# A change to a kernel

A Trainium2 kernel in Tile for eight cores. Each change is traced through the code before it is run; then its result is given, and at the end why.

## The inputs

From the reference program:

~~~python
D_MODEL = 1024
BATCH = 1
SEQ = 512
DEPTH = 2
HEAD_DIM = 64
HEADS_PER_GROUP = 4
GROUP_WIDTH = HEADS_PER_GROUP * HEAD_DIM
N_MIXERS = 4
D_MIX = N_MIXERS * GROUP_WIDTH
MLA_Q_RANK = 192
MLA_KV_RANK = 128
MLA_NOPE_DIM = HEAD_DIM
MLA_ROPE_DIM = 32
MLA_V_DIM = HEAD_DIM
ROPE_THETA = 10000.0
Q_BLOCK = 128
MOBA_BLOCK = 256
MOBA_TOPK = 3
MOBA_Q_CHUNK = 32
CONV_WIDTH = 31
NUM_BUCKETS = 32
MAX_DISTANCE = 1024
NORM_EPS = 1e-6
COLS_MLA = MLA_Q_RANK + MLA_KV_RANK + MLA_ROPE_DIM
COLS_SB = 3 * GROUP_WIDTH
COLS_MOBA = 3 * GROUP_WIDTH
COLS_CONV = 2 * GROUP_WIDTH
COLS_GATE = D_MIX
D_IN_PROJ = COLS_MLA + COLS_SB + COLS_MOBA + COLS_CONV + COLS_GATE
SPLITS = [COLS_MLA, COLS_MLA + COLS_SB, COLS_MLA + COLS_SB + COLS_MOBA,
          COLS_MLA + COLS_SB + COLS_MOBA + COLS_CONV]
kernel_name = "hymba_mla_stickbreak_moba_conformer"
_drawn_inputs = setup_float32
def setup_float32(seed: int = 0) -> dict:
    key = jax.random.key(0)
    ks = jax.random.split(key, 16)
    f32 = jnp.float32
    def nrm(k, shape, fan_in):
        return jax.random.normal(k, shape, f32) * (fan_in ** -0.5)
    def gain(k, shape):
        return 1.0 + 0.05 * jax.random.normal(k, shape, f32)
    return {
        "x": jax.random.normal(ks[0], (BATCH, SEQ, D_MODEL), f32),
        "pre_norm_g": gain(ks[1], (DEPTH, D_MODEL)),
        "w_in": nrm(ks[2], (DEPTH, D_MODEL, D_IN_PROJ), D_MODEL),
        "mla_q_norm_g": gain(ks[3], (DEPTH, MLA_Q_RANK)),
        "mla_w_uq": nrm(ks[4], (DEPTH, MLA_Q_RANK, HEADS_PER_GROUP * (MLA_NOPE_DIM + MLA_ROPE_DIM)), MLA_Q_RANK),
        "mla_kv_norm_g": gain(ks[5], (DEPTH, MLA_KV_RANK)),
        "mla_w_ukv": nrm(ks[6], (DEPTH, MLA_KV_RANK, HEADS_PER_GROUP * (MLA_NOPE_DIM + MLA_V_DIM)), MLA_KV_RANK),
        "rel_bias": 0.2 * jax.random.normal(ks[7], (NUM_BUCKETS, HEADS_PER_GROUP), f32),
        "conv_dw_w": nrm(ks[8], (DEPTH, CONV_WIDTH, GROUP_WIDTH), CONV_WIDTH),
        "conv_dw_b": 0.02 * jax.random.normal(ks[9], (DEPTH, GROUP_WIDTH), f32),
        "conv_ln_g": gain(ks[10], (DEPTH, GROUP_WIDTH)),
        "conv_ln_b": 0.02 * jax.random.normal(ks[11], (DEPTH, GROUP_WIDTH), f32),
        "conv_pw_w": nrm(ks[12], (DEPTH, GROUP_WIDTH, GROUP_WIDTH), GROUP_WIDTH),
        "conv_pw_b": 0.02 * jax.random.normal(ks[13], (DEPTH, GROUP_WIDTH), f32),
        "w_out": nrm(ks[14], (DEPTH, D_MIX, D_MODEL), D_MIX),
        "post_norm_g": gain(ks[15], (DEPTH, D_MODEL)),
    }
def setup_float32(seed=0):
    import zlib
    import numpy as np
    out = dict(_drawn_inputs(seed))
    spreads = {}
    factors = {'mla_q_norm_g': 6.989,
     'mla_kv_norm_g': 3.938,
     'conv_ln_b': 3.807,
     'conv_dw_b': 2.779,
     'conv_pw_b': 3.793}
    for name, (base, spread) in spreads.items():
        noise = np.random.default_rng([zlib.crc32(name.encode()), seed]).standard_normal(out[name].shape)
        drawn = base * np.exp(spread * noise) if base else spread * noise
        out[name] = __import__('jax').numpy.asarray(drawn.astype(out[name].dtype))
    for name, factor in factors.items():
        out[name] = (out[name] * factor).astype(out[name].dtype)
    return out
def setup_inputs():
    return {k: jnp.asarray(v).astype(jnp.bfloat16) for k, v in setup_float32(0).items()}
~~~

## The kernel

This version passes the check below. Parts that the changes do not touch are left out, as marked.

~~~python
import contextlib
import math
import numpy as np
import concourse.bass as bass
from concourse import mybir
BF = mybir.dt.bfloat16
F32 = mybir.dt.float32
F32R = mybir.dt.float32r
ACT = mybir.ActivationFunctionType
OP = mybir.AluOpType
AX = mybir.AxisListType
GROUPS = [list(range(8))]
EPS = 1e-6
WARM0 = 7
NEG = -30000.0
BUCKET_STARTS = [1, 2, 3, 4, 5, 6, 7, 8, 9, 10, 11, 12, 13, 14, 15, 16,
                 21, 27, 35, 46, 59, 77, 99, 128, 166, 216, 280, 363, 470]
def input_shard_spec():
    return {"x": (None, ("core_a", "core_b", "hbm"), None)}
def bf16_array(a):
    import ml_dtypes
    return np.asarray(a, np.float32).astype(ml_dtypes.bfloat16)
def constants():
    p = np.arange(128)
    ident = np.eye(128)
# ... lines 26 to 28 left out
    pair = ((p[:, None] % 64) == (p[None, :] % 64)).astype(np.float32) / 1024.0
# ... lines 30 to 41 left out
    cf = np.zeros((8, 128, 320), np.float32)
# ... lines 43 to 58 left out
def kernel(tc, ins, outs):
# ... lines 60 to 65 left out
    bvec = nc.dram_tensor("bias_vec", [4096], BF)
# ... lines 67 to 69 left out
    thf = tpid % 2
    w_in, w_out = ins["w_in"], ins["w_out"]
    with tc.sbuf_pool(name="sb", bufs=1) as sb, \
            tc.psum_pool(name="ps", bufs=1) as pp, contextlib.ExitStack() as stack:
        def st(name, shape, dt=BF):
            return sb.tile(shape, dt, name=name)
        def tmp(name, shape, dt=BF):
            return sb.tile(shape, dt, name=name, tag=name)
        def bank(b, dt=F32):
            return pp.tile([128, 512 if dt == F32 else 1024], dt, name=f"bank{b}", tag=f"b{b}")
        def order(inst, after, sync=True):
            cls = mybir.DependencyClass.Sync if sync else mybir.DependencyClass.NoSync
            tc.add_manual_dep(inst.ins, after.ins.name,
                              mybir.DependencyInfo(cls, mybir.DependencyReason.DATA), reason="order")
        def load(out, in_, after=None, eng=None):
            d = (eng or nc.sync).dma_start(out=out, in_=in_)
            if after is not None:
                order(d, after)
            return d
        class InOrder:
            def __init__(self, eng):
                self.eng, self.last = eng, None
# ... lines 92 to 96 left out
            def __getattr__(self, name):
                call = getattr(self.eng, name)
                return lambda *a, **k: self.follow(call(*a, **k))
        pe, pool, vec, act = (InOrder(e) for e in (nc.tensor, nc.gpsimd, nc.vector, nc.scalar))
        xb = st("xb", [128, 512])
        for half in range(2):
# ... lines 103 to 105 left out
        ident, pair_b = ip[:, 0:128], ip[:, 128:256]
# ... lines 107 to 113 left out
        cf = st("cf", [128, 320], F32)
        junkw = st("junkw", [128, 512])
        pool.memset(junkw[:], 0.0)
        pair = st("pair", [128, 128], F32)
        vec.tensor_copy(pair[:], pair_b)
        def warm(n):
            w = bank(7)
            for _ in range(n):
                pe.matmul(w[:], junkw[:, 0:128], junkw[:], start=True, stop=True)
        warm(WARM0)
        gpre = st("gpre", [128, 2, 512])
        gpost = st("gpost", [128, 2, 512])
        def load_gain(t, src, l, after=None):
            for half in range(2):
                a = src[l:l + 1, 512 * half:512 * half + 512]
                load(out=t[64 * half:64 * half + 64, l], in_=bass.AP(
                    tensor=a.tensor, offset=a.offset, ap=[[0, 64], [1, 512]]), after=after)
# ... lines 131 to 133 left out
        oh = sb.tile([33, 1024], BF, name="oh", tag="yn")
# ... lines 135 to 142 left out
        def wi(l):
            return w_in[l].rearrange("(c p) n -> p c n", p=128)
        def load_wm(l, after=None):
            wm = wms[l]
            load(out=wm[:, :, 0:352], in_=wi(l)[:, :, 0:352], after=after)
        def swap_wm(l):
            wm = wms[l]
            pool.tensor_copy(wm[:, :, 352:368], wm[:, :, 336:352])
            pool.tensor_copy(wm[:, :, 368:384], wm[:, :, 320:336])
        def load_qkv(l, i, after=None):
            for m in range(2):
                d = load(out=wqkvs[l][:, :, i, m, :],
                         in_=wi(l)[:, :, bass.ds(352 + 768 * m + 256 * i + sh * 64, 64)], after=after)
            return d
        def load_wc(l, after=None):
            for i in range(2):
                d = load(out=wcs[l][:, :, i, :], in_=wi(l)[:, :, bass.ds(1888 + 256 * i + spid * 32, 32)],
                         after=after)
            return d
        def load_wg(l, after=None):
            for m in range(3):
                load(out=wghs[l][:, :, m], in_=wi(l)[:, :, bass.ds(2400 + 256 * m + sh * 64, 64)], after=after)
        def load_wgc(l, after=None):
            load(out=wgcs[l][:], in_=wi(l)[:, :, 3168:3424], after=after)
        def load_wo(l, after=None):
            load(out=wos[l][:, 4:8, :], in_=w_out[l][512:1024].rearrange("(c p) n -> p c n", p=128),
                 after=after)
            for m in range(2):
                d = load(out=wos[l][64 * m:64 * m + 64, 0:4, :],
                         in_=w_out[l][256 * m:256 * m + 256].rearrange("(h d) n -> d h n", d=64),
                         after=after)
            return d
# ... lines 175 to 191 left out
        bv = sb.tile([4, 1024], BF, name="bv", tag="ge")
        hank = st("hank", [128, 2, 512])
        lnp = st("lnp", [128, 2, 2, 2])
        lnpf = st("lnpf", [128, 2, 2, 2], F32)
        wpw = st("wpw", [128, 2, 2, 256])
        pwb = st("pwb", [128, 2, 2])
        def bias_table():
            for i in range(2):
                ps = bank(5 + i)
                pe.matmul(ps[0:4, :], relb[:], oh[:, 512 * i:512 * i + 512], start=True, stop=True)
                (vec.tensor_copy if i else act.copy)(bv[:, 512 * i:512 * i + 512], ps[0:4, :])
        def store_bias(after):
            d = load(out=bvec[:].rearrange("(h n) -> h n", h=4), in_=bv[:])
            order(d, after, sync=False)
        def load_hank():
            for pb in range(4):
                a = bvec[bass.ds(sh * 1024 + 32 + 64 * pb - 32 * shf, 1)]
                load(out=hank[32 * pb:32 * pb + 32], in_=bass.AP(
                    tensor=a.tensor, offset=a.offset, ap=[[1, 32], [256, 2], [1, 512]]))
        def load_mla(after):
            load(out=uqa[:], in_=uq[:, 0:128, bass.ds(sh * 96, 96)].rearrange("l r n -> r l n"), after=after)
            load(out=uqb[:], in_=uq[:, 128:192, bass.ds(sh * 96, 96)].rearrange("l r n -> r l n"), after=after)
            load(out=ukv[:], in_=ins["mla_w_ukv"][:, :, bass.ds(sh * 128, 128)].rearrange("l r n -> r l n"),
                 after=after)
# ... lines 216 to 233 left out
        qpad = [[st(f"qpad{m}", [128, 256]) for m in range(2)]] * 2
        vpad = [[st(f"vpad{m}", [128, 4, 128]) for m in range(2)]] * 2
# ... lines 236 to 239 left out
        ident_r = st("ident_r", [128, 128], F32R)
# ... lines 241 to 245 left out
        wuqa = st("wuqa", [128, 2, 128], F32R)
        wuqb = st("wuqb", [64, 2, 128], F32R)
        wukv = st("wukv", [128, 2, 128], F32R)
        def cast_mla():
            for dst, src in ((wuqa, uqa), (wuqb, uqb)):
                pool.tensor_copy(dst[:, :, 0:96], src[:])
                pool.tensor_copy(dst[:, :, 96:112], src[:, :, 80:96])
                pool.tensor_copy(dst[:, :, 112:128], src[:, :, 64:80])
            pool.tensor_copy(wukv[:], ukv[:])
# ... lines 255 to 263 left out
        diag_left = [list(range(31)), list(range(31))]
        def make_diag(l, eng, n):
            for t in diag_left[l][:n]:
                if eng is act:
                    eng.mul(diag[l][:, t, :], ident, dwts[l][:, t:t + 1])
                else:
                    eng.tensor_scalar(diag[l][:, t, :], ident, dwts[l][:, t:t + 1], None, OP.mult)
            diag_left[l] = diag_left[l][n:]
        epst = st("epst", [128, 1], F32)
        pool.memset(epst[:], EPS)
        def rsqrt(out, in_):
            act.activation(out, in_, ACT.Ln, bias=epst[0:out.shape[0], :])
            act.activation(out, out, ACT.Exp, scale=-0.5)
        def rstd_pair(name, ss):
            ps = bank(3)
            pe.matmul(ps[:, 0:1], pair[:], ss, start=True, stop=True)
            r = tmp(name, [128, 1], F32)
            rsqrt(r[:], ps[:, 0:1])
            return r
        def sum_squares(name, src):
            junk = tmp("sqjunk", [128, 512])
            ss = tmp(name, [128, 1], F32)
            act.activation(junk[:], src, ACT.Square, accum_out=ss[:])
            return ss
# ... lines 288 to 297 left out
        slots = list(cc.sems)
        def broadcast(dst, src, pattern, how):
            recv = slots.pop(0)
            with tc.high_priority():
                inc = cc.remote_dma_broadcast_einops(dst, src, remote_sem=recv, **{how: pattern})
                pool.follow(cc.last_trigger)
                cc.wait_inc(recv, inc, acquire=[dst])
                e = pool.memset(evt[0:1, len(slots):len(slots) + 1], 0.0)
            return e
        stat = st("stat", [128, 4], F32)
        wrow = [4 * (k % 2) + k // 2 for k in range(8)]
        def mm(*a, **k):
            k["skip_group_check"] = True
            return pe.matmul(*a, **k)
        def sig_min(e, v):
            vec.tensor_scalar(e, v, -40.0, None, OP.max)
        def sig_act(e):
            act.activation(e, e, ACT.Exp, scale=-1.0)
            act.activation(e, e, ACT.Ln, bias=1.0)
            act.activation(e, e, ACT.Exp, scale=-1.0)
        def times(out, a, b):
            vec.tensor_tensor(out, a, b, OP.mult)
        xcur = xb[:]
        for l in range(2):
            wm, wqkv, wc, wgh, wgc, wo = wms[l], wqkvs[l], wcs[l], wghs[l], wgcs[l], wos[l]
            if l == 0:
                junk = tmp("sqjunk", [128, 512])
                act.activation(junk[:], xcur, ACT.Square, accum_out=stat[:, 3:4])
                rstd = rstd_pair("prs", stat[:, 3:4])
            h = tmp("h", [128, 512], F32R)
            tp = bank(2)
            hgs = hgs_all[l]
            hts = []
            htl = tmp("htl", [128, 8, 64])
            halves = [slice(256 * i, 256 * i + 256) for i in range(2)]
            for cols in halves:
                vec.scalar_tensor_tensor(h[:, cols], xcur[:, cols], rstd[:], gpre[:, l, cols],
                                               OP.mult, OP.mult)
            for i, cols in enumerate(halves):
                for j in (2 * i, 2 * i + 1):
                    mm(tp[:, 128 * j:128 * j + 128], h[:, 128 * j:128 * j + 128], ident_r[:],
                       start=True, stop=True)
                ht = st(f"ht{l}{i}", [128, 4, 64])
                (act.copy if i else vec.tensor_copy)(
                    ht[:].rearrange("p c r -> p (c r)"), tp[:, cols])
                e_h = broadcast(hgs[i][:], ht[:], "R p c a -> S p c R a", how="repeat")
                hts.append(ht)
            for i in range(2):
                vec.tensor_tensor(
                    htl[:, 4 * i:4 * i + 4].rearrange("p c r -> p (c r)"), tp[:, 256 * i:256 * i + 256],
                    hts[i][:].rearrange("p c r -> p (c r)"), OP.subtract)
            def own(k):
                return hts[k // 4][:, k % 4, :]
            def full(k):
                return hgs[k // 4], k % 4
            if l == 0:
                swap_wm(0)
                taps_table()
                bias_table()
                warm(4)
                store_bias(e_h)
                load_qkv(0, 0, after=e_h)
# ... lines 360 to 365 left out
            else:
                load_qkv(1, 2, after=e_h)
                load_wgc(1, after=e_h)
                load_wg(1, after=e_h)
            lat = bank(6)
            latv = lat[:, 0:192].rearrange("p (s r) -> p s r", s=3)
            for s, pieces in enumerate((((0, 0, 128),), ((0, 128, 192), (64, 320, 384)), ((0, 192, 320),))):
                for k in range(8):
                    for p0, c0, c1 in pieces:
                        p1 = p0 + c1 - c0
                        for n, src in enumerate((own(k), htl[:, k, :])):
                            mm(latv[p0:p1, s, :], wm[:, wrow[k], c0:c1], src,
                               start=k == 0 and n == 0, stop=k == 7 and n == 1, tile_position=(0, p0))
            if l == 0:
                make_diag(0, vec, 12)
                make_diag(1, act, 12)
            warm(2)
            lsq = tmp("lsq", [128, 3, 64])
            act.activation(lsq[:], latv, ACT.Square)
            lst = bank(4)
            mm(lst[:, 0:64], ones[:], lsq[:, 0, :], start=True, stop=False)
            mm(lst[:, 0:64], ones[0:64, :], lsq[0:64, 1, :], start=False, stop=True)
            mm(lst[:, 64:128], ones15[:], lsq[:, 2, :], start=True, stop=True)
            lrs = tmp("lrs", [128, 2, 64], F32)
            lts = st(f"lts{l}", [128, 3, 64], F32R)
            pool.memset(lts[96:128, 1, :].bitcast(F32), 0.0)
            k1 = tmp("k1", [96, 64], F32)
            k2 = tmp("k2", [96, 64], F32)
            vec.tensor_tensor(k1[64:96, :], latv[64:96, 1, :], cf[64:96, 0:64], OP.mult)
            vec.tensor_tensor(k2[64:96, :], latv[96:128, 1, :], cf[96:128, 0:64], OP.mult)
            vec.tensor_tensor(lts[64:96, 1, :], k1[64:96, :], k2[64:96, :], OP.add)
            act.activation(lrs[:].rearrange("p s r -> p (s r)"), lst[:, 0:128], ACT.Ln,
                                 bias=epst[:], scale=1.0 / 192)
            act.activation(lrs[:], lrs[:], ACT.Exp, scale=-0.5)
            for s, n, r in ((0, 128, 0), (1, 64, 0), (2, 128, 1)):
                vec.scalar_tensor_tensor(lts[0:n, s, :], latv[0:n, s, :], glat[0:n, l, s:s + 1],
                                               lrs[0:n, r, :], OP.mult, OP.mult)
            lg = lgs[l]
            e_l = broadcast(lg[:], lts[:], "R p s a -> S p s R a", how="repeat")
            if l == 0:
                load_wgc(0, after=e_l)
                load_wo(0, after=e_l)
                load_gain(gpost, ins["post_norm_g"], 0, e_l)
                load_gain(gpre, ins["pre_norm_g"], 1, e_l)
                load_gain(gpost, ins["post_norm_g"], 1, e_l)
                make_diag(1, act, 15)
                cast_mla()
                make_diag(0, vec, 19)
            else:
                load_wo(1, after=e_l)
            sgo = tmp("sgo", [128, 256])
            sgm = tmp("sgm", [64, 256])
            sgc = tmp("sgc", [128, 128])
            def conv_gate():
                gp = bank(5)
                for o in range(2):
                    for k in range(8):
                        mm(gp[:, 64 * o:64 * o + 64], wgc[:, wrow[k], 128 * o:128 * o + 128], own(k),
                           start=k == 0, stop=k == 7)
                e = tmp("gec", [128, 128], F32)
                sig_min(e[:], gp[:, 0:128])
                sig_act(e[:])
                times(sgc[:], gp[:, 0:128], e[:])
            if l == 1:
                conv_gate()
            kps = bank(2)
            for k in range(8):
                hg, kk = full(k)
                mm(kps[:], wqkv[:, wrow[k], 1].rearrange("p m d -> p (m d)"), hg[:, kk],
                   start=k == 0, stop=k == 7)
            kT = tmp("kT", [128, 512])
            act.copy(kT[:], kps[:])
            qps = bank(3)
            for k in range(8):
                hg, kk = full(k)
                mm(qps[:, 0:256], wqkv[:, wrow[k], 0].rearrange("p m d -> p (m d)"),
                   hg[:, kk, :, bass.ds(thf * 32, 32)], start=k == 0, stop=k == 7)
            act.mul(qpad[0][0][0:64, :], qps[0:64, 0:256], 0.125)
            vec.tensor_scalar(qpad[0][1][64:128, :], qps[64:128, 0:256], 0.125, None, OP.mult)
            def moba_mask(s, t):
                n = 512 if t else 256
                mm(s[:, 0:n], anti, hank[:, 1 - t, 0:n], start=False, stop=True)
            def mla_mask(s, t):
                mm(s[:, 256 * t:256 * t + 256], ident, ml_mask, start=False, stop=True)
            class Softmax:
                def __init__(self, tag, banks):
                    self.tag, self.banks = tag, banks
                def scores(self, q, k, mask):
                    s0, s1 = bank(self.banks[0]), bank(self.banks[1])
                    mm(s0[:, 0:256], q[:, 0:128], k[:, 0:256], start=True, stop=False)
                    mask(s0, 0)
                    mm(s1[:], q[:, 128:256], k[:, 0:512], start=True, stop=False)
                    mask(s1, 1)
                    self.s = ((s0, 0, 256), (s1, 256, 512))
                    self.nm = tmp(f"nm{self.tag}", [128, 2], F32)
                    for t, (s, lo, n) in enumerate(self.s):
                        vec.tensor_reduce(self.nm[:, t:t + 1], s[:, 0:n], AX.X, OP.max, negate=True)
                def exps(self):
                    self.rs = tmp(f"rs{self.tag}", [128, 2], F32)
                    self.P = tmp(f"P{self.tag}", [128, 768])
                    for t, (s, lo, n) in enumerate(self.s):
                        act.activation(self.P[:, lo:lo + n], s[:, 0:n], ACT.Exp,
                                             bias=self.nm[:, t:t + 1], accum_out=self.rs[:, t:t + 1])
                def norm(self):
                    vec.reciprocal(self.rs[:], self.rs[:])
                    self.D = tmp(f"D{self.tag}", [128, 2, 128])
                    for t in range(2):
                        vec.tensor_scalar(self.D[:, t, :], ident, self.rs[:, t:t + 1], None, OP.mult)
                def transposes(self):
                    P, D = self.P, self.D
                    pa, pb = bank(self.banks[1]), bank(self.banks[0])
                    for kb in range(2):
                        mm(pa[:, 256 * kb:256 * kb + 128], P[:, 128 * kb:128 * kb + 128], D[:, 0, :],
                           start=True, stop=True)
                        mm(pa[:, 256 * kb + 128:256 * kb + 256], P[:, 256 + 128 * kb:384 + 128 * kb],
                           D[:, 1, :], start=True, stop=True)
                    for kb in range(2, 4):
                        mm(pb[:, 128 * (kb - 2):128 * (kb - 1)], P[:, 256 + 128 * kb:384 + 128 * kb],
                           D[:, 1, :], start=True, stop=True)
                    self.PT = tmp(f"PT{self.tag}", [128, 768])
                    act.copy(self.PT[:, 0:512], pa[:])
                    vec.tensor_copy(self.PT[:, 512:768], pb[:, 0:256])
            def pv(o, v, PT, first, last):
                for kb in range(4):
                    if kb < 2:
                        mm(o[:, 0:256], v(kb), PT[:, 256 * kb:256 * kb + 256], start=first and kb == 0,
                           stop=False)
                    else:
                        mm(o[:, 128:256], v(kb), PT[:, 256 + 128 * kb:384 + 128 * kb], start=False,
                           stop=last and kb == 3)
# ... lines 496 to 513 left out
            def zreg(kb, t):
                if kb < 2:
                    return za[:, 256 * kb + 128 * t:256 * kb + 128 * t + 128]
                return zb[:, 128 * (kb - 2):128 * (kb - 2) + 128]
# ... lines 518 to 549 left out
            def spreg(kb, t):
                if kb < 2:
                    return sps[0][:, 256 * kb + 128 * t:256 * kb + 128 * t + 128]
                return sps[1][:, 128 * (kb - 2):128 * (kb - 2) + 128]
# ... lines 554 to 557 left out
            cvs = tmp("cvs", [128, 128])
            act.activation(cvs[:], cv[:, 0:128], ACT.Identity, bias=dwb[:, l:l + 1])
            mm(za[:, 0:256], neg_tri, sps[0][:, 0:256], start=False, stop=False)
            mm(za[:, 0:256], neg_one, sps[0][:, 256:512], start=False, stop=False)
            mm(za[:, 256:512], neg_tri, sps[0][:, 256:512], start=False, stop=False)
            for kb in range(2):
                for k2 in (2, 3):
                    mm(zreg(kb, 1), neg_one, spreg(k2, 1), start=False, stop=k2 == 3)
            mm(zb[:, 0:256], neg_tri, sps[1][:], start=False, stop=False)
            mm(zb[:, 0:128], neg_one, sps[1][:, 128:256], start=False, stop=True)
            aT = tmp("aT", [128, 768])
            act.activation(aT[:, 0:512], za[:], ACT.Exp)
            act.activation(aT[:, 512:768], zb[:, 0:256], ACT.Exp)
            ups = bank(3)
            mm(ups[:, 0:256], wuqa[:, l, :], lg[:, 0, :, bass.ds(thf * 32, 32)], start=True, stop=False)
            mm(ups[:, 0:256], wuqb[:, l, :], lg[0:64, 1, :, bass.ds(thf * 32, 32)], start=False, stop=True)
            knp = bank(2)
            mm(knp[:], wukv[:, l, :], lg[:, 2], start=True, stop=True)
            km = tmp("km", [96, 512], F32R)
            pool.tensor_copy(km[64:96, :].rearrange("p (r a) -> p r a", r=8), lg[64:96, 1])
            vmp = bank(5)
            for t in range(4):
                mm(vmp[:, 64 * t:64 * t + 64], lg[:, 2, 2 * t:2 * t + 2, :].rearrange("p r a -> p (r a)"),
                   wukv[:, l, 64:128], start=True, stop=True)
            vpv = vps[:].rearrange("p (t m d) -> p t m d", t=4, m=2)
            vmo = tmp("vmo", [128, 4, 64])
            vec.tensor_copy(vmo[:], vpv[:, :, 1, :])
            vec.tensor_copy(vpad[0][1][:, :, 64:128], vpv[:, :, 0, :])
            moba.transposes()
            qm = tmp("qm", [96, 256], F32R)
            r1 = tmp("r1", [96, 256], F32)
            r2 = tmp("r2", [96, 256], F32)
            vec.tensor_tensor(r1[64:96, :], ups[64:96, 0:256], cf[64:96, 64:320], OP.mult)
            vec.tensor_tensor(r2[64:96, :], ups[96:128, 0:256], cf[96:128, 64:320], OP.mult)
            vec.tensor_tensor(qm[64:96, :], r1[64:96, :], r2[64:96, :], OP.add)
            act.mul(qm[0:64, :], ups[0:64, 0:256], 96 ** -0.5)
            act.copy(km[0:64, :], knp[0:64, :])
            ctp = bank(4, BF)
            for i in range(2):
                pe.transpose(ctp[0:64, 128 * i:128 * i + 128], cvs[:, 64 * i:64 * i + 64], ident)
            csrc = st(f"csrc{l}", [64, 8, 32])
            vec.tensor_copy(
                csrc[:].rearrange("p (j i) c -> p i j c", i=2),
                ctp[0:64, 0:256].rearrange("p (i j c) -> p i j c", i=2, j=4))
            cg = cgs[l]
            broadcast(cg[:], csrc[:], "R p S a -> S p R a", how="rearrange")
            gp = bank(1)
            for k in range(8):
                hg, kk = full(k)
                mm(gp[:, 0:256], wgh[:, wrow[k], 0:2].rearrange("p m d -> p (m d)"),
                   hg[:, kk, :, bass.ds(thf * 32, 32)], start=k == 0, stop=k == 7)
            ge0 = tmp("ge0", [128, 256], F32)
            sig_min(ge0[:], gp[:, 0:256])
            sig_act(ge0[:])
            mla = Softmax("a", (3, 2))
            mla.scores(qm, km, mla_mask)
            vec.tensor_copy(vpad[0][0][:, :, 0:64], vmp[:, 0:256].rearrange("p (t d) -> p t d", t=4))
            times(sgo[:], gp[:, 0:256], ge0[:])
            for k in range(8):
                hg, kk = full(k)
                mm(gp[0:64, 256:512], wgh[:, wrow[k], 2], hg[:, kk, :, bass.ds(thf * 32, 32)],
                   start=k == 0, stop=k == 7)
            ge1 = tmp("ge1", [64, 256], F32)
            sig_min(ge1[:], gp[0:64, 256:512])
            mla.exps()
            sig_act(ge1[:])
            mla.norm()
            ob = bank(7)
            pv(ob[0:64], lambda kb: vmo[:, kb, :], moba.PT, True, True)
            oa = bank(0)
            pv(oa, lambda kb: vpad[0][1][:, kb, :], aT, True, False)
            times(sgm[:], gp[0:64, 256:512], ge1[:])
            obs = st(f"obs{l}", [64, 8, 32])
            times(obs[:].rearrange("p s a -> p (s a)"), ob[0:64, 0:256], sgm[:])
            obg = obgs[l]
            broadcast(obg[:], obs[:], "R p S a -> S p R a", how="rearrange")
            if l == 0:
                conv_gate()
            mla.transposes()
            cgf = cg[:].rearrange("p r c -> p (r c)")
            bst = tmp("bst", [64, 6], F32)
            vec.bn_stats(bst[:], cgf)
            bag = tmp("bag", [64, 2], F32)
            vec.bn_aggr(bag[:], bst[:])
            crs = tmp("crs", [64, 1], F32)
            rsqrt(crs[:], bag[:, 1:2])
            cn = tmp("cn", [64, 256])
            vec.tensor_scalar(cn[:], cgf, bag[:, 0:1], crs[:], OP.subtract, OP.mult)
            pv(oa, lambda kb: vpad[0][0][:, kb, :], mla.PT, False, True)
            oas = st(f"oas{l}", [128, 8, 32])
            times(oas[:].rearrange("p s a -> p (s a)"), oa[:, 0:256], sgo[:])
            oag = oags[l]
            e_o = broadcast(oag[:], oas[:], "R p S a -> S p R a", how="rearrange")
            if l == 0:
                load_wm(1, after=e_o)
                load_qkv(1, 1, after=e_o)
                load_qkv(1, 0, after=e_o)
                load_wc(1, after=e_o)
                swap_wm(1)
            stp = bank(4, BF)
            for c in range(2):
                pe.transpose(stp[:, 64 * c:64 * c + 64], cn[:, 128 * c:128 * c + 128], ident[0:64, 0:64])
            if l == 0:
                vec.tensor_copy(lnpf[:], lnp[:])
            cv2 = tmp("cv2", [128, 2, 64], F32)
            cse = tmp("cse", [128, 128], F32)
            for c in range(2):
                vec.tensor_scalar(cv2[:, c, :], stp[:, 64 * c:64 * c + 64], lnpf[:, 0, l, c:c + 1],
                                        lnpf[:, 1, l, c:c + 1], OP.mult, OP.add)
            cv2f = cv2[:].rearrange("p c r -> p (c r)")
            sig_min(cse[:], cv2f)
            sig_act(cse[:])
            sT = tmp("sT", [128, 2, 64])
            times(sT[:].rearrange("p c r -> p (c r)"), cv2f, cse[:])
            pw = bank(6)
            yc = tmp("yc", [128, 2, 64])
            for o in range(2):
                for c in range(2):
                    mm(pw[:, 64 * o:64 * o + 64], wpw[:, l, c, 128 * o:128 * o + 128], sT[:, c, :],
                       start=c == 0, stop=c == 1)
            for o in range(2):
                vec.scalar_tensor_tensor(yc[:, o, :], pw[:, 64 * o:64 * o + 64], pwb[:, l, o:o + 1],
                                               sgc[:, 64 * o:64 * o + 64], OP.add, OP.mult)
            ym = tmp("ym", [128, 2, 64])
            obv = obg[:].rearrange("p (g o f) a -> p g o (f a)", g=2, o=2)
            for o in range(2):
                vec.tensor_copy(ym[64 * o:64 * o + 64], obv[:, :, o, :])
            ya = oag[:].rearrange("p (c f) a -> p c (f a)", c=4)
            yp = bank(5)
            chunks = [(ym[:, c, :], 4 + c) for c in range(2)] + [(yc[:, c, :], 6 + c) for c in range(2)] + \
                [(ya[:, c, :], c) for c in range(4)]
            for n, (y, c) in enumerate(chunks):
                for half in range(2):
                    mm(yp[64 * half:64 * half + 64, :], y, wo[:, c, 512 * half:512 * half + 512],
                       start=n == 0, stop=n == 7, tile_position=(0, 64 * half))
            if l == 0:
                make_diag(1, act, 4)
                yg = tmp("yg", [128, 512], F32)
                vec.tensor_tensor(yg[:], yp[:], gpost[:, 0, :], OP.mult)
                junk = tmp("sqjunk", [128, 512])
                act.activation(junk[:], yp[:], ACT.Square, accum_out=stat[:, 0:1])
                junk2 = tmp("sqjunk2", [128, 512])
                act.activation(junk2[:], yg[:], ACT.Square, accum_out=stat[:, 2:3])
                junk3 = tmp("sqjunk3", [128, 512])
                vec.tensor_tensor_reduce(junk3[:], yg[:], xcur, 2.0, 0.0, OP.mult, OP.add,
                                               stat[:, 1:2])
                warm(8)
                sp_ = bank(3)
                mm(sp_[:, 0:4], pair[:], stat[:], start=True, stop=True)
                warm(8)
                spc = tmp("spc", [128, 3], F32)
                vec.tensor_copy(spc[:], sp_[:, 1:4])
                r = tmp("yr", [128, 1], F32)
                rsqrt(r[:], sp_[:, 0:1])
                tt = tmp("ytt", [128, 2], F32)
                vec.scalar_tensor_tensor(tt[:, 0:1], spc[:, 1:2], r[:], spc[:, 0:1], OP.mult, OP.add)
                vec.scalar_tensor_tensor(tt[:, 1:2], tt[:, 0:1], r[:], spc[:, 2:3], OP.mult, OP.add)
                rstd = tmp("yrstd", [128, 1], F32)
                rsqrt(rstd[:], tt[:, 1:2])
                xn = st("xn0", [128, 512], F32)
                vec.scalar_tensor_tensor(xn[:], yg[:], r[:], xcur, OP.mult, OP.add)
            else:
                yss = sum_squares("yss", yp[:])
                yrs = rstd_pair("yrs", yss[:])
                xn = st("xn1", [128, 512])
                yn = tmp("yn", [128, 512], F32)
                for i in range(2):
                    cols = slice(256 * i, 256 * i + 256)
                    vec.scalar_tensor_tensor(yn[:, cols], yp[:, cols], yrs[:], gpost[:, l, cols],
                                                   OP.mult, OP.mult)
                    vec.tensor_tensor(xn[:, cols], yn[:, cols], xcur[:, cols], OP.add)
            xcur = xn[:]
        for i in range(2):
            xall = xalls[i]
            broadcast(xall[:], xcur[:, 256 * i:256 * i + 256], "R p f -> S p R f", how="repeat")
            for half in range(2):
                lo = 512 * half + 256 * i
                nc.sync.dma_start(out=outs[0][0][:, lo:lo + 256].rearrange("(r p) d -> p r d", p=64),
                                  in_=xall[64 * half:64 * half + 64])
~~~

## The check

Each version is built for the chip and then run in the instruction-level simulator with its race detector on. The run must end, and the outputs must be finite and agree with the reference within bounds. A version can fail by a data race, a semaphore race, a deadlock, NaN or inf, wrong values, a read of memory that it has not written, or a refusal by the build. The simulator fills memory that was never written with NaN and refuses most reads of bytes that still belong to an earlier tile. Tile gives a tile its slot at its first write; tiles of one tag take their slots in the order in which the code first writes them, while other ready work may be reordered; a deadlock over slots is found when the kernel is built. The race detector takes semaphore waits and drains, with what follows from them, as order. Queue order serves between TensorE's matmuls and transposes, except in the row-tile case below; on another engine it does not order a compute instruction's write after an earlier compute instruction's read, whatever the distance. It also counts as data races, when nothing orders them, two engines on one PSUM bank and 32-partition quadrant, reads included; two matmuls from different row tiles of one tiling mode into one bank and quadrant; and two Pool instructions in which different Q7 cores both read or both write the same 16 partitions, the cores being counted from each operand's start partition. A wait on an engine's compute instruction covers its earlier compute instructions. Most reads of SBUF or PSUM bytes last written under another tensor's name are refused, padding included.

## Change 1, to the kernel above

~~~diff
--- before.py
+++ after.py
@@ -304,7 +304,8 @@
                 cc.wait_inc(recv, inc, acquire=[dst])
                 e = pool.memset(evt[0:1, len(slots):len(slots) + 1], 0.0)
             return e
-        stat = st("stat", [128, 4], F32)
+        stats = [st(f"stat{q}", [128, 4], F32) for q in range(2)]
+        vec.memset(stats[1][:], 0.0)
         wrow = [4 * (k % 2) + k // 2 for k in range(8)]
         def mm(*a, **k):
             k["skip_group_check"] = True
@@ -321,11 +322,11 @@
         for l in range(2):
             wm, wqkv, wc, wgh, wgc, wo = wms[l], wqkvs[l], wcs[l], wghs[l], wgcs[l], wos[l]
             if l == 0:
-                junk = tmp("sqjunk", [128, 512])
-                act.activation(junk[:], xcur, ACT.Square, accum_out=stat[:, 3:4])
-                rstd = rstd_pair("prs", stat[:, 3:4])
+                junk = tmp("yg", [128, 512], F32)
+                act.activation(junk[:], xcur, ACT.Square, accum_out=stats[0][:, 3:4])
+                rstd = rstd_pair("prs", stats[0][:, 3:4])
             h = tmp("h", [128, 512], F32R)
-            tp = bank(2)
+            tps = (bank(2), bank(4))
             hgs = hgs_all[l]
             hts = []
             htl = tmp("htl", [128, 8, 64])
@@ -335,16 +336,16 @@
                                                OP.mult, OP.mult)
             for i, cols in enumerate(halves):
                 for j in (2 * i, 2 * i + 1):
-                    mm(tp[:, 128 * j:128 * j + 128], h[:, 128 * j:128 * j + 128], ident_r[:],
+                    mm(tps[i][:, 128 * (j % 2):128 * (j % 2) + 128], h[:, 128 * j:128 * j + 128], ident_r[:],
                        start=True, stop=True)
                 ht = st(f"ht{l}{i}", [128, 4, 64])
                 (act.copy if i else vec.tensor_copy)(
-                    ht[:].rearrange("p c r -> p (c r)"), tp[:, cols])
+                    ht[:].rearrange("p c r -> p (c r)"), tps[i][:, 0:256])
                 e_h = broadcast(hgs[i][:], ht[:], "R p c a -> S p c R a", how="repeat")
                 hts.append(ht)
             for i in range(2):
                 vec.tensor_tensor(
-                    htl[:, 4 * i:4 * i + 4].rearrange("p c r -> p (c r)"), tp[:, 256 * i:256 * i + 256],
+                    htl[:, 4 * i:4 * i + 4].rearrange("p c r -> p (c r)"), tps[i][:, 0:256],
                     hts[i][:].rearrange("p c r -> p (c r)"), OP.subtract)
             def own(k):
                 return hts[k // 4][:, k % 4, :]
@@ -378,10 +379,16 @@
                                start=k == 0 and n == 0, stop=k == 7 and n == 1, tile_position=(0, p0))
             if l == 0:
                 make_diag(0, vec, 12)
-                make_diag(1, act, 12)
-            warm(2)
+                make_diag(1, act, 8)
             lsq = tmp("lsq", [128, 3, 64])
             act.activation(lsq[:], latv, ACT.Square)
+            kps = bank(2)
+            def k_mm(ks):
+                for k in ks:
+                    hg, kk = full(k)
+                    mm(kps[:], wqkv[:, wrow[k], 1].rearrange("p m d -> p (m d)"), hg[:, kk],
+                       start=k == 0, stop=k == 7)
+            k_mm(range(4))
             lst = bank(4)
             mm(lst[:, 0:64], ones[:], lsq[:, 0, :], start=True, stop=False)
             mm(lst[:, 0:64], ones[0:64, :], lsq[0:64, 1, :], start=False, stop=True)
@@ -404,11 +411,6 @@
             e_l = broadcast(lg[:], lts[:], "R p s a -> S p s R a", how="repeat")
             if l == 0:
                 load_wgc(0, after=e_l)
-                load_wo(0, after=e_l)
-                load_gain(gpost, ins["post_norm_g"], 0, e_l)
-                load_gain(gpre, ins["pre_norm_g"], 1, e_l)
-                load_gain(gpost, ins["post_norm_g"], 1, e_l)
-                make_diag(1, act, 15)
                 cast_mla()
                 make_diag(0, vec, 19)
             else:
@@ -416,23 +418,20 @@
             sgo = tmp("sgo", [128, 256])
             sgm = tmp("sgm", [64, 256])
             sgc = tmp("sgc", [128, 128])
-            def conv_gate():
+            def conv_gate_mm():
                 gp = bank(5)
                 for o in range(2):
                     for k in range(8):
                         mm(gp[:, 64 * o:64 * o + 64], wgc[:, wrow[k], 128 * o:128 * o + 128], own(k),
                            start=k == 0, stop=k == 7)
+                return gp
+            def conv_gate_act():
+                gp = gcp
                 e = tmp("gec", [128, 128], F32)
                 sig_min(e[:], gp[:, 0:128])
                 sig_act(e[:])
                 times(sgc[:], gp[:, 0:128], e[:])
-            if l == 1:
-                conv_gate()
-            kps = bank(2)
-            for k in range(8):
-                hg, kk = full(k)
-                mm(kps[:], wqkv[:, wrow[k], 1].rearrange("p m d -> p (m d)"), hg[:, kk],
-                   start=k == 0, stop=k == 7)
+            k_mm(range(4, 8))
             kT = tmp("kT", [128, 512])
             act.copy(kT[:], kps[:])
             qps = bank(3)
@@ -441,7 +440,7 @@
                 mm(qps[:, 0:256], wqkv[:, wrow[k], 0].rearrange("p m d -> p (m d)"),
                    hg[:, kk, :, bass.ds(thf * 32, 32)], start=k == 0, stop=k == 7)
             act.mul(qpad[0][0][0:64, :], qps[0:64, 0:256], 0.125)
-            vec.tensor_scalar(qpad[0][1][64:128, :], qps[64:128, 0:256], 0.125, None, OP.mult)
+            act.mul(qpad[0][1][64:128, :], qps[64:128, 0:256], 0.125)
             def moba_mask(s, t):
                 n = 512 if t else 256
                 mm(s[:, 0:n], anti, hank[:, 1 - t, 0:n], start=False, stop=True)
@@ -568,30 +567,6 @@
             aT = tmp("aT", [128, 768])
             act.activation(aT[:, 0:512], za[:], ACT.Exp)
             act.activation(aT[:, 512:768], zb[:, 0:256], ACT.Exp)
-            ups = bank(3)
-            mm(ups[:, 0:256], wuqa[:, l, :], lg[:, 0, :, bass.ds(thf * 32, 32)], start=True, stop=False)
-            mm(ups[:, 0:256], wuqb[:, l, :], lg[0:64, 1, :, bass.ds(thf * 32, 32)], start=False, stop=True)
-            knp = bank(2)
-            mm(knp[:], wukv[:, l, :], lg[:, 2], start=True, stop=True)
-            km = tmp("km", [96, 512], F32R)
-            pool.tensor_copy(km[64:96, :].rearrange("p (r a) -> p r a", r=8), lg[64:96, 1])
-            vmp = bank(5)
-            for t in range(4):
-                mm(vmp[:, 64 * t:64 * t + 64], lg[:, 2, 2 * t:2 * t + 2, :].rearrange("p r a -> p (r a)"),
-                   wukv[:, l, 64:128], start=True, stop=True)
-            vpv = vps[:].rearrange("p (t m d) -> p t m d", t=4, m=2)
-            vmo = tmp("vmo", [128, 4, 64])
-            vec.tensor_copy(vmo[:], vpv[:, :, 1, :])
-            vec.tensor_copy(vpad[0][1][:, :, 64:128], vpv[:, :, 0, :])
-            moba.transposes()
-            qm = tmp("qm", [96, 256], F32R)
-            r1 = tmp("r1", [96, 256], F32)
-            r2 = tmp("r2", [96, 256], F32)
-            vec.tensor_tensor(r1[64:96, :], ups[64:96, 0:256], cf[64:96, 64:320], OP.mult)
-            vec.tensor_tensor(r2[64:96, :], ups[96:128, 0:256], cf[96:128, 64:320], OP.mult)
-            vec.tensor_tensor(qm[64:96, :], r1[64:96, :], r2[64:96, :], OP.add)
-            act.mul(qm[0:64, :], ups[0:64, 0:256], 96 ** -0.5)
-            act.copy(km[0:64, :], knp[0:64, :])
             ctp = bank(4, BF)
             for i in range(2):
                 pe.transpose(ctp[0:64, 128 * i:128 * i + 128], cvs[:, 64 * i:64 * i + 64], ident)
@@ -600,7 +575,38 @@
                 csrc[:].rearrange("p (j i) c -> p i j c", i=2),
                 ctp[0:64, 0:256].rearrange("p (i j c) -> p i j c", i=2, j=4))
             cg = cgs[l]
-            broadcast(cg[:], csrc[:], "R p S a -> S p R a", how="rearrange")
+            e_c = broadcast(cg[:], csrc[:], "R p S a -> S p R a", how="rearrange")
+            if l == 0:
+                load_wo(0, after=e_c)
+                load_gain(gpost, ins["post_norm_g"], 0, e_c)
+                load_gain(gpre, ins["pre_norm_g"], 1, e_c)
+                load_gain(gpost, ins["post_norm_g"], 1, e_c)
+            ups = bank(3)
+            mm(ups[:, 0:256], wuqa[:, l, :], lg[:, 0, :, bass.ds(thf * 32, 32)], start=True, stop=False)
+            mm(ups[:, 0:256], wuqb[:, l, :], lg[0:64, 1, :, bass.ds(thf * 32, 32)], start=False, stop=True)
+            knp = bank(2)
+            mm(knp[:], wukv[:, l, :], lg[:, 2], start=True, stop=True)
+            km = tmp("km", [96, 512], F32R)
+            pool.tensor_copy(km[64:96, :].rearrange("p (r a) -> p r a", r=8), lg[64:96, 1])
+            if l == 0:
+                make_diag(1, nc.gpsimd, 8)
+            vmp = bank(5)
+            for t in range(4):
+                mm(vmp[:, 64 * t:64 * t + 64], lg[:, 2, 2 * t:2 * t + 2, :].rearrange("p r a -> p (r a)"),
+                   wukv[:, l, 64:128], start=True, stop=True)
+            qm = tmp("qm", [96, 256], F32R)
+            r1 = tmp("r1", [96, 256], F32)
+            r2 = tmp("r2", [96, 256], F32)
+            vec.tensor_tensor(r1[64:96, :], ups[64:96, 0:256], cf[64:96, 64:320], OP.mult)
+            vec.tensor_tensor(r2[64:96, :], ups[96:128, 0:256], cf[96:128, 64:320], OP.mult)
+            vec.tensor_tensor(qm[64:96, :], r1[64:96, :], r2[64:96, :], OP.add)
+            act.copy(km[0:64, :], knp[0:64, :])
+            act.mul(qm[0:64, :], ups[0:64, 0:256], 96 ** -0.5)
+            vpv = vps[:].rearrange("p (t m d) -> p t m d", t=4, m=2)
+            vmo = tmp("vmo", [128, 4, 64])
+            vec.tensor_copy(vmo[:], vpv[:, :, 1, :])
+            vec.tensor_copy(vpad[0][1][:, :, 64:128], vpv[:, :, 0, :])
+            moba.transposes()
             gp = bank(1)
             for k in range(8):
                 hg, kk = full(k)
@@ -611,38 +617,57 @@
             sig_act(ge0[:])
             mla = Softmax("a", (3, 2))
             mla.scores(qm, km, mla_mask)
-            vec.tensor_copy(vpad[0][0][:, :, 0:64], vmp[:, 0:256].rearrange("p (t d) -> p t d", t=4))
-            times(sgo[:], gp[:, 0:256], ge0[:])
+            gq = bank(6)
             for k in range(8):
                 hg, kk = full(k)
-                mm(gp[0:64, 256:512], wgh[:, wrow[k], 2], hg[:, kk, :, bass.ds(thf * 32, 32)],
+                mm(gq[0:64, 0:256], wgh[:, wrow[k], 2], hg[:, kk, :, bass.ds(thf * 32, 32)],
                    start=k == 0, stop=k == 7)
-            ge1 = tmp("ge1", [64, 256], F32)
-            sig_min(ge1[:], gp[0:64, 256:512])
             mla.exps()
-            sig_act(ge1[:])
             mla.norm()
+            vec.tensor_copy(vpad[0][0][:, :, 0:64], vmp[:, 0:256].rearrange("p (t d) -> p t d", t=4))
+            if l == 0:
+                vec.tensor_copy(lnpf[:], lnp[:])
+            times(sgo[:], gp[:, 0:256], ge0[:])
             ob = bank(7)
             pv(ob[0:64], lambda kb: vmo[:, kb, :], moba.PT, True, True)
             oa = bank(0)
             pv(oa, lambda kb: vpad[0][1][:, kb, :], aT, True, False)
-            times(sgm[:], gp[0:64, 256:512], ge1[:])
+            gcp = conv_gate_mm()
+            ge1 = tmp("ge1", [64, 256], F32)
+            sig_min(ge1[:], gq[0:64, 0:256])
+            sig_act(ge1[:])
+            def conv_norm():
+                cgf = cg[:].rearrange("p r c -> p (r c)")
+                bst = tmp("bst", [64, 6], F32)
+                vec.bn_stats(bst[:], cgf)
+                bag = tmp("bag", [64, 2], F32)
+                vec.bn_aggr(bag[:], bst[:])
+                crs = tmp("crs", [64, 1], F32)
+                rsqrt(crs[:], bag[:, 1:2])
+                cn = tmp("cn", [64, 256])
+                vec.tensor_scalar(cn[:], cgf, bag[:, 0:1], crs[:], OP.subtract, OP.mult)
+                stp = bank(4, BF)
+                for c in range(2):
+                    pe.transpose(stp[:, 64 * c:64 * c + 64], cn[:, 128 * c:128 * c + 128], ident[0:64, 0:64])
+                cv2 = tmp("cv2", [128, 2, 64], F32)
+                cse = tmp("cse", [128, 128], F32)
+                for c in range(2):
+                    vec.tensor_scalar(cv2[:, c, :], stp[:, 64 * c:64 * c + 64], lnpf[:, 0, l, c:c + 1],
+                                            lnpf[:, 1, l, c:c + 1], OP.mult, OP.add)
+                cv2f = cv2[:].rearrange("p c r -> p (c r)")
+                sig_min(cse[:], cv2f)
+                sig_act(cse[:])
+                sT = tmp("sT", [128, 2, 64])
+                times(sT[:].rearrange("p c r -> p (c r)"), cv2f, cse[:])
+                return sT
+            if l == 1:
+                sT = conv_norm()
+            mla.transposes()
+            times(sgm[:], gq[0:64, 0:256], ge1[:])
             obs = st(f"obs{l}", [64, 8, 32])
             times(obs[:].rearrange("p s a -> p (s a)"), ob[0:64, 0:256], sgm[:])
             obg = obgs[l]
             broadcast(obg[:], obs[:], "R p S a -> S p R a", how="rearrange")
-            if l == 0:
-                conv_gate()
-            mla.transposes()
-            cgf = cg[:].rearrange("p r c -> p (r c)")
-            bst = tmp("bst", [64, 6], F32)
-            vec.bn_stats(bst[:], cgf)
-            bag = tmp("bag", [64, 2], F32)
-            vec.bn_aggr(bag[:], bst[:])
-            crs = tmp("crs", [64, 1], F32)
-            rsqrt(crs[:], bag[:, 1:2])
-            cn = tmp("cn", [64, 256])
-            vec.tensor_scalar(cn[:], cgf, bag[:, 0:1], crs[:], OP.subtract, OP.mult)
             pv(oa, lambda kb: vpad[0][0][:, kb, :], mla.PT, False, True)
             oas = st(f"oas{l}", [128, 8, 32])
             times(oas[:].rearrange("p s a -> p (s a)"), oa[:, 0:256], sgo[:])
@@ -654,21 +679,9 @@
                 load_qkv(1, 0, after=e_o)
                 load_wc(1, after=e_o)
                 swap_wm(1)
-            stp = bank(4, BF)
-            for c in range(2):
-                pe.transpose(stp[:, 64 * c:64 * c + 64], cn[:, 128 * c:128 * c + 128], ident[0:64, 0:64])
-            if l == 0:
-                vec.tensor_copy(lnpf[:], lnp[:])
-            cv2 = tmp("cv2", [128, 2, 64], F32)
-            cse = tmp("cse", [128, 128], F32)
-            for c in range(2):
-                vec.tensor_scalar(cv2[:, c, :], stp[:, 64 * c:64 * c + 64], lnpf[:, 0, l, c:c + 1],
-                                        lnpf[:, 1, l, c:c + 1], OP.mult, OP.add)
-            cv2f = cv2[:].rearrange("p c r -> p (c r)")
-            sig_min(cse[:], cv2f)
-            sig_act(cse[:])
-            sT = tmp("sT", [128, 2, 64])
-            times(sT[:].rearrange("p c r -> p (c r)"), cv2f, cse[:])
+            conv_gate_act()
+            if l == 0:
+                sT = conv_norm()
             pw = bank(6)
             yc = tmp("yc", [128, 2, 64])
             for o in range(2):
@@ -683,49 +696,51 @@
             for o in range(2):
                 vec.tensor_copy(ym[64 * o:64 * o + 64], obv[:, :, o, :])
             ya = oag[:].rearrange("p (c f) a -> p c (f a)", c=4)
-            yp = bank(5)
+            yps = (bank(5), bank(7))
             chunks = [(ym[:, c, :], 4 + c) for c in range(2)] + [(yc[:, c, :], 6 + c) for c in range(2)] + \
                 [(ya[:, c, :], c) for c in range(4)]
-            for n, (y, c) in enumerate(chunks):
-                for half in range(2):
-                    mm(yp[64 * half:64 * half + 64, :], y, wo[:, c, 512 * half:512 * half + 512],
-                       start=n == 0, stop=n == 7, tile_position=(0, 64 * half))
-            if l == 0:
-                make_diag(1, act, 4)
-                yg = tmp("yg", [128, 512], F32)
-                vec.tensor_tensor(yg[:], yp[:], gpost[:, 0, :], OP.mult)
-                junk = tmp("sqjunk", [128, 512])
-                act.activation(junk[:], yp[:], ACT.Square, accum_out=stat[:, 0:1])
-                junk2 = tmp("sqjunk2", [128, 512])
-                act.activation(junk2[:], yg[:], ACT.Square, accum_out=stat[:, 2:3])
-                junk3 = tmp("sqjunk3", [128, 512])
-                vec.tensor_tensor_reduce(junk3[:], yg[:], xcur, 2.0, 0.0, OP.mult, OP.add,
-                                               stat[:, 1:2])
-                warm(8)
-                sp_ = bank(3)
-                mm(sp_[:, 0:4], pair[:], stat[:], start=True, stop=True)
-                warm(8)
+            for lo, hi in ((0, 2), (2, 4), (4, 8)):
+                for q in range(2):
+                    for n in range(lo, hi):
+                        y, c = chunks[n]
+                        for half in range(2):
+                            c0 = 512 * half + 256 * q
+                            mm(yps[q][64 * half:64 * half + 64, 0:256], y, wo[:, c, c0:c0 + 256],
+                               start=n == 0, stop=n == 7, tile_position=(0, 64 * half))
+                if hi == 4:
+                    warm(6)
+            junks = [tmp(f"sqjunk{n}", [128, 256]) for n in range(3)]
+            yg = tmp("yg", [128, 512], F32)
+            if l == 0:
+                make_diag(1, act, 31)
+            for q, cols in enumerate(halves):
+                act.activation(junks[0][:], yps[q][:, 0:256], ACT.Square, accum_out=stats[q][:, 0:1])
+                vec.tensor_tensor(yg[:, cols], yps[q][:, 0:256], gpost[:, l, cols], OP.mult)
+            if l == 0:
+                for q, cols in enumerate(halves):
+                    act.activation(junks[1][:], yg[:, cols], ACT.Square, accum_out=stats[q][:, 2:3])
+                    vec.tensor_tensor_reduce(junks[2][:], yg[:, cols], xcur[:, cols], 2.0, 0.0,
+                                                   OP.mult, OP.add, stats[q][:, 1:2])
+            n = 4 if l == 0 else 1
+            warm(4)
+            sp_ = bank(3)
+            for q in range(2):
+                mm(sp_[:, 0:n], pair[:], stats[q][:, 0:n], start=q == 0, stop=q == 1)
+            if l == 0:
+                warm(7)
+            r = tmp("yr", [128, 1], F32)
+            rsqrt(r[:], sp_[:, 0:1])
+            if l == 0:
                 spc = tmp("spc", [128, 3], F32)
                 vec.tensor_copy(spc[:], sp_[:, 1:4])
-                r = tmp("yr", [128, 1], F32)
-                rsqrt(r[:], sp_[:, 0:1])
                 tt = tmp("ytt", [128, 2], F32)
                 vec.scalar_tensor_tensor(tt[:, 0:1], spc[:, 1:2], r[:], spc[:, 0:1], OP.mult, OP.add)
                 vec.scalar_tensor_tensor(tt[:, 1:2], tt[:, 0:1], r[:], spc[:, 2:3], OP.mult, OP.add)
                 rstd = tmp("yrstd", [128, 1], F32)
                 rsqrt(rstd[:], tt[:, 1:2])
-                xn = st("xn0", [128, 512], F32)
-                vec.scalar_tensor_tensor(xn[:], yg[:], r[:], xcur, OP.mult, OP.add)
-            else:
-                yss = sum_squares("yss", yp[:])
-                yrs = rstd_pair("yrs", yss[:])
-                xn = st("xn1", [128, 512])
-                yn = tmp("yn", [128, 512], F32)
-                for i in range(2):
-                    cols = slice(256 * i, 256 * i + 256)
-                    vec.scalar_tensor_tensor(yn[:, cols], yp[:, cols], yrs[:], gpost[:, l, cols],
-                                                   OP.mult, OP.mult)
-                    vec.tensor_tensor(xn[:, cols], yn[:, cols], xcur[:, cols], OP.add)
+            xn = st(f"xn{l}", [128, 512], F32 if l == 0 else BF)
+            for cols in halves:
+                vec.scalar_tensor_tensor(xn[:, cols], yg[:, cols], r[:], xcur[:, cols], OP.mult, OP.add)
             xcur = xn[:]
         for i in range(2):
             xall = xalls[i]
~~~

### Trace

1. The diff in order.
 - `stat` becomes `stats[0..1]`, with `vec.memset(stats[1][:], 0.0)`.
 - The first Square's junk moves to tag `yg`, F32.
 - `tp` in bank 2 becomes `tps` in banks 2 and 4.
 - The act share of `make_diag(1, ...)` drops from 12 to 8 and `warm(2)` goes; `kps` in bank 2 now opens before `lst` and is filled in two parts.
 - The loads of `wo`, `gpost` and `gpre` move from after `e_l` to after `e_c`.
 - `conv_gate` splits into a matmul part in bank 5 and an activation part.
 - The second `qpad` scaling moves from vec to act.
 - The `ups`, `knp`, `km`, `vmp` and `qm` block moves below the `csrc` broadcast, and `make_diag(1, nc.gpsimd, 8)` is added.
 - The third gate moves from bank 1 to `gq` in bank 6.
 - `conv_norm` is placed before `mla.transposes()` for l=1 and after `oas` for l=0.
 - `yp` in bank 5 becomes `yps = (bank(5), bank(7))`, with a three-stage chunk loop holding `warm(6)`.
 - The tail statistics are computed in halves for both layers.

2. Stats. Are columns read before they are written? For l=0 `stats[0]` column 3 comes from the first Square, columns 0 and 2 from act, and column 1 from `tensor_tensor_reduce`. `stats[1]` column 3 is never produced, but the memset writes it to zero. The matmul `stats[q][:, 0:n]` with n=4 adds the column 3 of q=0 to that zero. For l=1, n=1 and column 0 of each half is rewritten. Every byte read has a writer under its own name.

3. `tps`. For i=0, j is 0, 1; for i=1, j is 2, 3. `128 * (j % 2)` gives columns 0 and 128 each time, so each bank holds 256 fp32 columns. The copies and the `htl` subtraction read `tps[i][:, 0:256]`. The widths agree. `kps` in bank 2 waits for the vec subtraction from `tps[0]`, which waits for nothing later on PE. `lst` in bank 4 likewise follows `tps[1]`. No cycle starts there.

4. `kps` split. `k_mm(range(4))` has start at k=0 and `k_mm(range(4, 8))` has stop at k=7. Between them PE writes `lst` in bank 4, a different bank, so its `first_mm` does not clear the written-bits of bank 2. No other printed group enters bank 2 in between. The sum is kept.

5. Moved block. `ups` (bank 3) and `knp` (bank 2) are now written after `ctp` and the broadcast. `km[64:96]` is filled by pool from `lg[64:96, 1]` in SBUF, legal for Pool. `qm`, `vmo` and `moba.transposes()` keep their producers ahead of them. The lines that hold `za`, `zb`, `vps` and `moba.scores` are left out, so their banks cannot be listed.

6. `make_diag(1, nc.gpsimd, 8)`. The `else` branch issues `eng.tensor_scalar` on `ident` and `dwts`, both SBUF, so the memory is legal. The engine passed is raw, outside `InOrder`. Its operands begin at partition 0 over 128 partitions, while the `km` copy begins at partition 64, so partitions 64 to 95 belong to cores 0 and 1 in one and to cores 4 and 5 in the other. Does anything wait between them? No printed data edge joins them, since `km` and `diag` share no bytes. The Trainium skill's GPSIMD page states that consecutive Pool instructions are no barrier between the cores. Whether Tile makes the one wait for the other is not shown here, so a doubt stands. The body of `follow` is left out, so it cannot be told what the ordered pool instructions get, but these eight do not pass through it.

7. Diagonal count. For l=1: act takes 8, gpsimd takes 8, and `make_diag(1, act, 31)` slices the remaining 15. The total is 31. For l=0: 12 + 19 = 31. Both lists are complete before their layer's convolution.

8. Gates. `gq` in bank 6 has its readers `sig_min` and `times(sgm...)`, both before `pw = bank(6)` is first written. `gcp` in bank 5 follows `vmp`, whose last reader, the `vpad[0][0]` copy, is printed before it. `conv_gate_act` reads `gcp` before `yps[0]` opens bank 5. In l=0 `lnpf` is copied before `conv_norm` reads it. These tags hand over in order.

9. Chunk loop, first trip: lo=0, hi=2. For q=0, n=0 and 1 write `yps[0]` in bank 5. For q=1, n=0 and 1 write `yps[1]`, taking the slot of tag `b7`, after `times(obs..., ob[0:64, 0:256], ...)` has read `ob` and freed it. The two halves use `tile_position=(0, 0)` and `(0, 64)`, which are column tiles on disjoint partitions with the same row tile.

10. Middle trip: lo=2, hi=4. n=2 and 3 are added to both banks; stop is set only at n=7, so both groups remain open. Then `if hi == 4: warm(6)` runs. Which bank does it use? `warm` is unchanged: `w = bank(7)`, and `bank` returns `pp.tile(..., tag=f"b{b}")` from `tc.psum_pool(name="ps", bufs=1)`. So `w` is a new tile of tag `b7`, and the tag has one slot.

11. Can `w` take that slot? Its first write must follow the release of `yps[1]`, and a release depends on every accessor of the tile. The accessors still to come are the matmuls of the last trip (lo=4, hi=8, q=1, n=4 to 7), the act Square and the vec multiply by `gpost`.

12. Can those last matmuls run before `warm(6)`? Both are issued through `pe`, warm by `pe.matmul` and the chunks by `mm`, which returns `pe.matmul`. `pe` is `InOrder(nc.tensor)`, whose `__getattr__` passes every call to `follow`. The body is left out, but its `last` field and its name make each call come after the one before. So chunk n=4 follows the sixth warm matmul, the first warm matmul follows the release of `yps[1]`, and that release follows chunk n=7 of q=1. The chain closes on itself already in layer 0.

13. Could the tag order open the circle? Tiles of one tag are first written in code order, and `yps[1]` is written at n=0, before `w`. Placing `w` ahead of it is not available. The earlier `warm` calls close their tile before the next `b7` tile opens: `ob` is written after the `w` of earlier warms and read before `yps[1]`. In the old code `yp` was in bank 5, so no warm call met an open accumulation in bank 7. The later `warm(4)` comes after the Square and the multiply on `yps[1]`, whose waits lead to nothing later on PE.

14. Tail. `xn` is computed from `yg`, `r` and `xcur` by halves, and `yg` is F32 [128, 512] under tag `yg`, whose earlier tile `junk` is written only by the first Square. `sqjunk0..2` are 256 columns wide, matching the halves. For l=1, `pair` supplies the 1/1024 mean and the two accumulating matmuls in bank 3 sum both halves. No value fault appears.

15. Weighing. The Pool doubt of step 6 would be settled only in a run. The circle over slot `b7` in steps 10 to 13 exists on every schedule that keeps PE in order, and it is met while the kernel is built. The forecast is a deadlock: `warm(6)` asks for the bank that the open `yps[1]` holds until matmuls queued behind it have run.

Verdict before the run: it deadlocks (chance of passing: 4 in 100).

### Result

The version deadlocked.

~~~text
concourse.bass_interp.DeadlockException: Deadlock detected!
Tile bank7_866 (needed by I-867, InstMatmult from kernel.py::99) is waiting for a slot of tag 'b7' of pool 'ps' (bufs=1); all of that tag's slots are held by bank7_849.
If the tiles on a line above must be live at the same time, raise bufs= for their tag or give some of them another tag.
Core 0, ins I-868, InstMatmult from kernel.py::99 deadlocked waiting for instruction I-867, InstMatmult from kernel.py::99 to start in instruction I-868
Core 0, ins I-869, InstMatmult from kernel.py::99 deadlocked waiting for instruction I-868, InstMatmult from kernel.py::99 to start in instruction I-869
~~~

## Trying a fix

Steps 10 to 13 found it: bank7_849 is yps[1], bank7_866 the tile of warm(6), and I-867 its first matmul; I-868 and I-869 queue behind it. Bank 1 is free once sgo has read gp. Step 6's doubt about the Pool diagonals is meant to be mended too, through pool.

~~~diff
--- before.py
+++ after.py
@@ -590,5 +590,5 @@
             pool.tensor_copy(km[64:96, :].rearrange("p (r a) -> p r a", r=8), lg[64:96, 1])
             if l == 0:
-                make_diag(1, nc.gpsimd, 8)
+                make_diag(1, pool, 8)
             vmp = bank(5)
             for t in range(4):
@@ -697,5 +697,5 @@
                 vec.tensor_copy(ym[64 * o:64 * o + 64], obv[:, :, o, :])
             ya = oag[:].rearrange("p (c f) a -> p c (f a)", c=4)
-            yps = (bank(5), bank(7))
+            yps = (bank(5), bank(1))
             chunks = [(ym[:, c, :], 4 + c) for c in range(2)] + [(yc[:, c, :], 6 + c) for c in range(2)] + \
                 [(ya[:, c, :], c) for c in range(4)]
~~~

No warm call or other printed tile asks for bank 1 while yps[1] is open, and gp's last reader precedes it, so the circle is gone. The eight diagonals now follow the km copy in pool's chain. Whether follow supplies a wait on Pool cannot be told, since its body is left out. Faults in left-out lines or hidden by the build stop remain the main risk. Chance of passing: 80 in 100.

The patched version passed the check.

The run confirms that the patched version builds and passes; it was not run on a chip. Moving `yps[1]` to bank 1 cures the deadlock and keeps `warm(6)` and the split accumulators. The `pool` hunk was not tested alone, so "mended too" is not proven: it rests on a guess at the body of `follow`. It gives up the freedom to place the eight diagonals apart from the ordered Pool chain, perhaps more order than the check needs.

## Why change 1 failed

The rule that decides the case is one live tile per slot. It comes from `bufs=1` on the pool `ps`, and the message states it for tag `b7`. A tile requested while the only holder still has accessors behind it in the same in-order queue can never be placed. Before the change these lines were protected by `yp = bank(5)` and by having no warm call between the chunk matmuls.

On a chip. The build stops while the instructions are being ordered, so no program exists and nothing reaches a chip.

The trace in hindsight. The forecast was right, and by the true cause. Steps 10 to 13 decided it and hold. Step 12 took the PE order from the name and `last` field of `InOrder`, the body of `follow` being left out; the message supports it, since I-868 waits for I-867 and I-869 for I-868, and there would be no deadlock if the last chunk matmuls could go ahead of the warm ones. The Pool doubt of step 6 was not settled: the failing version stopped in the build, and the patched version sends those diagonals through `pool`, so no run shown tells whether the raw engine would have raced.

To carry over. When a filler such as `warm` is inserted between the matmuls of an open accumulation, compare the bank tag it allocates with the tags of the tiles that are open there, that is, already written and still to be accessed by instructions that must come after the filler. With one slot per tag and an in-order queue, such a match cannot be scheduled.
